# A change to a kernel

A Trainium2 kernel in raw Bass. Each change is traced through the code before it is run; then its result is given, and at the end why.

## The inputs

From the reference program:

~~~python
D_MODEL = 2048
BATCH = 1
SEQ = 256
DEPTH = 1
GRID_W = 64
CTX_LEN = 256
EPS = 1e-6
CONV_DIM = D_MODEL // 2
CONV_WIDTH = 31
SGU_DIM = D_MODEL // 2
SGU_CHUNK = 128
SGU_GROUPS = SGU_DIM // 128
NA_HEAD_DIM = 64
NA_HEADS = (D_MODEL // 2) // NA_HEAD_DIM
NA_DIM = NA_HEADS * NA_HEAD_DIM
NA_KH = 8
NA_KW = 16
N_BRANCH = 3
D_FF = 4 * D_MODEL
Q_OFF = 2 * CONV_DIM + 2 * SGU_DIM
K_OFF = Q_OFF + NA_DIM
V_OFF = K_OFF + NA_DIM
G_OFF = V_OFF + NA_DIM
IN_DIM = G_OFF + N_BRANCH * D_MODEL
NEG_INF = -1e30
DEPTH_2 = 2
CHUNK = 64
N_META = 16
Q_BLOCK = 128
N_MIXERS = 2
RMS_EPS = 1e-6
DA_HEADS = 8
DA_HEAD_DIM = D_MODEL // (2 * DA_HEADS)
DA_V_DIM = 2 * DA_HEAD_DIM
ROPE_THETA = 500000.0
ROPE_DIM = DA_HEAD_DIM // 4
POOL_WINDOWS = (2, 4, 8, 16)
POOL_GROUPS = len(POOL_WINDOWS)
POOL_GROUP_DIM = D_MODEL // POOL_GROUPS
N_ATTN_LAYERS = (DEPTH_2 + 1) // 2
N_POOL_LAYERS = DEPTH_2 // 2
_drawn_inputs = setup_inputs
def setup_inputs(seed=0):
    out = dict(first_inputs(seed))
    for name, value in second_inputs(seed + 1).items():
        if name != "x":
            out[name + "_2"] = value
    return out
def setup_inputs(seed=0):
    import zlib
    import numpy as np
    out = dict(_drawn_inputs(seed))
    spreads = {}
    factors = {'norm1_g': 2.981,
     'b_in': 7.701,
     'conv_b': 27.21,
     'conv_ln_g': 14.56,
     'conv_ln_b': 64.0,
     'sgu_ln_g': 6.454,
     'sgu_ln_b': 25.197,
     'sgu_b': 3.323,
     'na_rpb': 6.906,
     'b_o': 27.452,
     'b_ff1': 19.225,
     'b_ff2': 26.368,
     'attn_lambda_q1_2': 8.0,
     'norm2_g': 3.82}
    for name, (base, spread) in spreads.items():
        noise = np.random.default_rng([zlib.crc32(name.encode()), seed]).standard_normal(out[name].shape)
        drawn = base * np.exp(spread * noise) if base else spread * noise
        out[name] = jnp.asarray(drawn.astype(out[name].dtype))
    for name, factor in factors.items():
        out[name] = (out[name] * factor).astype(out[name].dtype)
    return out
~~~

## The kernel

This version passes the check below. Parts that the changes do not touch are left out, as marked.

~~~python
from contextlib import ExitStack
import numpy as np
import concourse.bass as bass
from concourse import mybir
F32 = mybir.dt.float32
F32R = mybir.dt.float32r
ALU = mybir.AluOpType
ACT = mybir.ActivationFunctionType
AX = mybir.AxisListType
D = 2048
T = 256
NM = 16
L = T + NM
LP = 288
KU = 8
NRAW = 4
NSPLIT = 5
# ... lines 18 to 21 left out
NSTART = 64 + NLEAD
MODS = (8, 9, 10, 11, 16, 17, 18, 19, 12, 13, 14, 15, 20, 21, 22, 23)
FIRST = 64 - 8 * len(WHOLE) + NLEAD
NEXTRA = 5
RAWS = 6
# ... lines 27 to 57 left out
class Count:
    def __init__(self, sem):
        self.sem, self.n = sem, 0
    def up(self):
        self.n += 1
        return self.sem, 1
# ... lines 64 to 66 left out
class Ticks:
# ... lines 68 to 72 left out
    def tick(self):
        for task in list(self.active):
            if next(task, Ticks) is Ticks:
# ... lines 76 to 123 left out
        for _ in range(1 + i % 2 if kv <= i < q else i % 3 < 2 if q <= i < glu else
                       i % 2 if sgu <= i < ff1 else i >= ff1 and i % 5 < 3):
# ... lines 126 to 147 left out
    at, n = [], 0
# ... lines 149 to 154 left out
def split_times(plan):
    act, dve, later = {FIRST - 1: []}, {FIRST - 1: []}, []
    place, use, done = NSTART, NSTART, set()
    n = sum(name != "mod" for name, _, _ in plan[NSTART:])
    def ahead(j, limit):
        nonlocal place
# ... lines 161 to 167 left out
    done.update(later[:AHEAD - 1])
    del later[:AHEAD - 1]
    for j in range(FIRST, FIRST + n):
# ... lines 171 to 177 left out
        done.update(dve[j])
        while use not in done:
            dve[j].append(later[0])
            done.add(later.pop(0))
        use += 1
    return act, dve
def build(nc, ar, out_d):
    ctx = ExitStack()
    with ctx:
        def sem(name):
# ... lines 188 to 199 left out
        for i in range(2):
            under.append(sb(f"under{i}", [128, 12, T], F32, over))
            extra.append(sb(f"raw{NRAW + i}", [128, KU * 128], F32, over))
# ... lines 203 to 207 left out
        raws = [sb(f"raw{i}", [128, KU * 128]) for i in range(NRAW)]
        his, los = [], []
        for i in range(NSPLIT):
            his.append(sb(f"hi{i}", [128, KU, 128], F32R))
            los.append(sb(f"lo{i}", [128, KU, 128], F32R))
        sb("after", [128, 128])
# ... lines 214 to 225 left out
        for i in range(2):
            extra.append(sb(f"raw{NRAW + 2 + i}", [128, KU * 128], F32, first, "right"))
# ... lines 228 to 237 left out
        extra.append(sb(f"raw{NRAW + 4}", [128, KU * 128], F32, first))
# ... lines 239 to 292 left out
        one = cst[:, C_ONE:C_ONE + 1]
# ... lines 294 to 297 left out
        def cols(name, n, at=0):
# ... lines 299 to 306 left out
        s_vec, s_cst, s_x, s_meta, s_ctx, s_ws, s_bs, s_out = (
            sem(f"s_{n}") for n in ("vec", "cst", "x", "meta", "ctx", "ws", "bs", "out"))
        s_raw = [sem(f"s_raw{i}") for i in range(NRAW + NEXTRA)]
        s_rpb = [sem(f"s_rpb{i}") for i in range(2)]
        s_dve, s_act = sem("s_dve_chain"), sem("s_act_chain")
        s_hi, s_lo, s_unit, s_mod, s_modt, s_modv = (
            sem(f"s_{n}") for n in ("hi", "lo", "unit", "mod", "modt", "modv"))
        s_sq, s_add, s_mean, s_root, s_row = (sem(f"s_{n}") for n in ("sq", "add", "mean", "root", "row"))
        s_rt, s_rb, s_ah = sem("rt"), sem("rb"), sem("ah")
        s_tanh, s_silu, s_lamp, s_lam, s_lame, s_setup = (
            sem(f"s_{n}") for n in ("tanh", "silu", "lamp", "lam", "lame", "setup"))
        s_m0p, s_m0e, s_m0t, s_m0v, s_mx, s_hx, s_lx, s_cs, s_sqx = (
            sem(f"s_{n}") for n in ("m0p", "m0e", "m0t", "m0v", "mx", "hx", "lx", "cs", "sqx"))
        s_k, s_vf, s_vt, s_vtok, s_q, s_mask, s_qk, s_bias, s_max, s_exp, s_pn, s_ptr, s_pta, s_ptv, s_av, s_na = (
            sem(f"s_{n}") for n in ("k", "vf", "vt", "vtok", "q", "mask", "qk", "bias", "max", "exp", "pn", "ptr",
                                    "pta", "ptv", "av", "na"))
        s_ge, s_gm, s_gt, s_gd, s_sgv, s_xc, s_xn, s_vn = (
            sem(f"s_{n}") for n in ("ge", "gm", "gt", "gd", "sgv", "xc", "xn", "vn"))
        s_ga, s_gb, s_u, s_cv, s_cn, s_ct, s_cy = (sem(f"s_{n}") for n in ("ga", "gb", "u", "cv", "cn", "ct", "cy"))
        s_vnt, s_vq, s_sp, s_sy, s_sx, s_bh, s_bl = (sem(f"s_{n}") for n in ("vnt", "vq", "sp", "sy", "sx", "bh", "bl"))
        s_gate, s_br, s_madd, s_mix, s_yh, s_yl, s_wo, s_h, s_al, s_sh, s_shl = (
            sem(f"s_{n}") for n in ("gate", "br", "madd", "mix", "yh", "yl", "wo", "h", "al", "sh", "shl"))
        s_f1, s_fr, s_fh, s_fl, s_f2, s_fx, s_m1, s_m2, s_m3, s_m4, s_m5, s_l1, s_fin = (
            sem(f"s_{n}") for n in ("f1", "fr", "fh", "fl", "f2", "fx", "m1", "m2", "m3", "m4", "m5", "l1", "fin"))
        s_cp, s_si, s_st, s_sd, s_rope, s_vkt, s_vk, s_dq, s_dm, s_de, s_aa, s_att, s_at, s_amt, s_am = (
            sem(f"s_{n}") for n in ("cp", "si", "st", "sd", "rope", "vkt", "vk", "dq", "dm", "de", "aa", "att", "at",
                                    "amt", "am"))
        s_nx, s_nh, s_nl = (sem(f"s_{n}") for n in ("nx", "nh", "nl"))
        s_o, s_on, s_oy, s_ow, s_z, s_p1, s_px, s_ph, s_grp, s_gx, s_gh = (
            sem(f"s_{n}") for n in ("o", "on", "oy", "ow", "z", "p1", "px", "ph", "grp", "gx", "gh"))
# ... lines 337 to 341 left out
        raw_at, load_no, before, loads, last = [], [], [], [0] * (NRAW + NEXTRA), {}
# ... lines 343 to 374 left out
        def _(e):
            nxt = 0
            def block_in():
                nonlocal nxt
# ... lines 379 to 381 left out
                src = ar["w_mod"][m, h] if name in ("mod", "mod0", "mods") else ar[name][m, h]
                if before[nxt] is not None:
                    e.wait_ge(*raw_free[before[nxt]])
                e.dma_start(raws[raw_at[nxt]][:, :], src).then_inc(s_raw[raw_at[nxt]], 16)
                nxt += 1
            def bias_in(h):
                for half in range(2):
                    src = bass.AP(rel.tensor, rel.offset + (h * 15 + 5 - half) * 128, [[1, 64], [128, 6], [1, 64]])
                    e.dma_start(Bt[h % 2][64 * half:64 * half + 64, :, :], src).then_inc(s_rpb[h % 2], 16)
            unit = FIRST - 1
            def units(n):
                nonlocal unit
                for _ in range(n):
                    unit += 1
                    for _ in dve_at[unit]:
                        block_in()
            e.dma_start(vec[:, :], ar["vec"]).then_inc(s_vec, 16)
            for _ in range(3):
                block_in()
            e.dma_start(cst[:, :], ar["cst"]).then_inc(s_cst, 16)
            block_in()
            e.dma_start(H[:, :, NM:L], ar["x"]).then_inc(s_x, 16)
            for _ in range(4):
                block_in()
            e.dma_start(ctxv, ar["ctx"]).then_inc(s_ctx, 16)
            for _ in range(NSTART + NRAW + len(dve_at[FIRST - 1]) - 8):
                block_in()
            units(32 - NLEAD)
            e.dma_start(H[:, :, 0:NM], ar["meta"]).then_inc(s_meta, 16)
            e.wait_ge(s_vtok, 8)
            for h in range(2):
                bias_in(h)
            for n in range(38):
                units(1)
                u = n - 3
                if 0 <= u < 32 and u % 2 and 1 <= u // 2 < 15:
                    h = u // 2 + 1
                    e.wait_ge(s_bias, 2 * (h - 2) + 2)
                    bias_in(h)
            units(26)
            e.wait_ge(s_na, 16)
            e.dma_start(WS, ar["sgu_w"]).then_inc(s_ws, 16)
            e.dma_start(BSr, ar["sgu_b"].partition_broadcast(128)).then_inc(s_bs, 16)
            units(len(place_of) - unit - 1)
            for n, (k0, k1) in enumerate(zip((0, *LAST), LAST)):
                e.wait_ge(s_fin, n + 1)
                e.dma_start(out_d[:, k0:k1, :], Z[:, k0:k1, 0:T]).then_inc(s_out, 16)
            e.wait_ge(s_out, 16 * len(LAST))
        @block.tensor
        def _(e):
            ticks = Ticks()
            spawn, tick, finish = ticks.spawn, ticks.tick, ticks.finish
            bank = [Bank(p) for p in acc]
            s0, s1, tb, xb = Bank(S0), Bank(S1), Bank(TB), Bank(XB)
            unit_at, tile_at = -1, 0
            def opened(b):
                if b.free is not None:
                    e.wait_ge(*b.free)
                return b
            def unit(b, k0, parts, start, stop, ready=None):
                nonlocal unit_at
                unit_at += 1
                j = unit_at
                for nb in mod_ends(j):
                    spawn(mod_turn(nb))
                hi, lo = his[j % NSPLIT], los[j % NSPLIT]
                e.wait_ge(s_hi, j + 1)
                for k in range(KU):
                    if ready is not None:
                        ready(k0 + k)
                    many = len(parts(0)) > 1
                    for i, (xh, xl, o) in enumerate(parts(k0 + k)):
                        e.matmul(b.ap[:, o], hi[:, k, :], xh, start=start and k + i == 0, stop=False,
                                 skip_group_check=many)
                        e.matmul(b.ap[:, o], hi[:, k, :], xl, start=False, stop=False, skip_group_check=many)
                        if k + i == 0:
                            e.wait_ge(s_lo, j + 1)
                        mm = e.matmul(b.ap[:, o], los[j % NSPLIT][:, k, :], xh, start=False,
                                      stop=stop and k == KU - 1, skip_group_check=many)
                mm.then_inc(s_unit, 1)
                tick()
            def gemm(parts, free, n=2, ready=None):
                nonlocal tile_at
                b = opened(bank[tile_at % 4])
                tile_at += 1
                for i in range(n):
                    unit(b, KU * i, parts, i == 0, i == n - 1, ready)
                b.free = free
            def units_together(bs, k0, parts, start, stop, ready):
                nonlocal unit_at
                j0 = unit_at + 1
                unit_at += len(bs)
                for k in range(KU):
                    ready(k0 + k)
                    (xh, xl, o), = parts(k0 + k)
                    for i, b in enumerate(bs):
                        hi, lo = his[(j0 + i) % NSPLIT], los[(j0 + i) % NSPLIT]
                        if k == 0:
                            e.wait_ge(s_hi, j0 + i + 1)
                        e.matmul(b.ap[:, o], hi[:, k, :], xh, start=start and k == 0, stop=False)
                        e.matmul(b.ap[:, o], hi[:, k, :], xl, start=False, stop=False)
                        if k == 0:
                            e.wait_ge(s_lo, j0 + i + 1)
                        mm = e.matmul(b.ap[:, o], lo[:, k, :], xh, start=False, stop=stop and k == KU - 1)
                        if k == KU - 1:
                            mm.then_inc(s_unit, 1)
                for _ in bs:
                    tick()
            def gemm_lead(parts, frees, ready, out=None, joint=(0, 0)):
                nonlocal tile_at
                bs = [bank[(tile_at + i) % 4] for i in range(4)]
                tile_at += 4
                for i in range(2):
                    if joint[i]:
                        if i == 0:
                            for b in bs[:joint[i]]:
                                opened(b)
                        units_together(bs[:joint[i]], KU * i, parts, i == 0, i == 1, ready)
                    for m, b in enumerate(bs):
                        if m >= joint[i]:
                            if i == 0:
                                opened(b)
                            unit(b, KU * i, parts, i == 0, i == 1, ready)
                        if i == 1:
                            b.free = frees(m)
                            if out is not None:
                                spawn(out(m))
            def mean(key, n, total=ssum, last=None):
                opened(xb)
                e.wait_ge(s_add, last)
                e.matmul(XB[:, 0:n], ones[:, :], sumv(total, n), start=True, stop=True).then_inc(s_mean, 1)
                xb.free = (s_root, MEAN[key] + 1) if key != "s2" else (s_l1, 1)
            def turned_mean(key, n, last, i):
                opened(xb)
                e.wait_ge(s_add, last)
                for c, t in enumerate(CHUNKS[n]):
                    e.matmul(XB[:, MCOL + c:MCOL + c + 1], ssum[:, t:t + 128], ones[:, 0:1], start=(c == 0),
                             stop=False, skip_group_check=True)
                e.wait_ge(s_sq, i + 1)
                for c, t in enumerate(CHUNKS[n]):
                    t -= L - n
                    mm = e.matmul(XB[:, MCOL + c:MCOL + c + 1], sqr[i % 2][:, max(t, 0):max(t, 0) + 128],
                                  ones[:, 0:1], start=False, stop=True, skip_group_check=True)
                mm.then_inc(s_mean, 1)
            def turned_back(n, times, free):
                e.wait_ge(s_rt, times)
                c1 = 0
                for c, t in enumerate(CHUNKS[n]):
                    c0, c1 = c1, t + 128 - (L - n)
                    mm = e.matmul(XB[:, c0:c1], rt[:, c:c + 1].broadcast_to([128, 128]),
                                  ident[:, 128 - (c1 - c0):128], start=True, stop=True)
                mm.then_inc(s_rb, 1)
                xb.free = free
            e.wait_ge(s_setup, 1)
            e.matmul(XB[:, 0:2], ones[:, :], vt[:, LAMC:LAMC + 2], start=True, stop=True).then_inc(s_lamp, 1)
            xb.free = (s_lame, 1)
            lat = lambda k: [(A1H[:, k, :], A1L[:, k, :], slice(0, T))]
            both = lambda k: [(A1H[:, k, :], A1L[:, k, :], slice(0, T)), (CH[:, k, :], CL[:, k, :], slice(T, 2 * T))]
            def norms():
                for c, key in enumerate(("x", "ctx")):
                    for _ in range(6 - 3 * c):
                        yield
                    opened(xb)
                    for k in range(16):
                        if k % 4 == 0:
                            e.wait_ge(s_sqx, 4 * c + k // 4 + 1)
                        mm = e.matmul(XB[:, 0:T], ones[:, :], squares[4 * c + k // 4][:, k % 4, :],
                                      start=(k == 0), stop=(k == 15))
                    mm.then_inc(s_mean, 1)
                    xb.free = (s_root, MEAN[key] + 1)
                    yield
            def mod0_turn(r):
                yield
                if r < 7:
                    yield
                opened(xb)
                e.wait_ge(s_cst, 16)
                e.wait_ge(s_m0e, r + 1)
                for j in range(4):
                    mm = e.matmul(XB[:, 2 * j:2 * j + 2], mrow[r % 2][0:4, 128 * j:128 * j + 128], comb[0:4, :],
                                  start=True, stop=True)
                mm.then_inc(s_m0t, 1)
                xb.free = (s_m0v, r + 1)
                yield
            spawn(norms())
            e.wait_ge(s_silu, 1)
            e.wait_ge(s_cs, 1)
            for i in range(NSTART):
                name, nb, q = plan[i]
                if name == "w_in":
                    b = opened(bank[nb - 40])
                    unit(b, 0, both, True, False, lambda k: e.wait_ge(s_lx, 2 * k + 2))
                    tick()
                    continue
                r = MOD0.index(nb)
                b = (s0, s1)[r % 2]
                if q == 0:
                    opened(b)
                if name == "mod0":
                    e.wait_ge(*landed(i))
                    for j in range(2):
                        k = 2 * q + j
                        mm = e.matmul(b.ap[0:2, :], vt[:, SC + 2 * k:SC + 2 * k + 2],
                                      raws[raw_at[i]][:, 512 * j:512 * j + 512], start=False, stop=False,
                                      skip_group_check=True)
                    mm.then_inc(s_m0p, 1)
                else:
                    unit_at += 1
                    u = unit_at
                    for part, ready in ((his, s_hi), (los, s_lo)):
                        w = part[u % NSPLIT][:, :, :].rearrange("p k m -> p (k m)")
                        e.wait_ge(ready, u + 1)
                        for j in range(2):
                            k = 2 * q + j
                            mm = e.matmul(b.ap[:, :], CS[:, 4 * k:4 * k + 128], w[:, 512 * j:512 * j + 512],
                                          start=(q == j == 0 and part is his), stop=(q == 7 and j == 1 and part is los),
                                          skip_group_check=True)
                    mm.then_inc(s_unit, 1)
                if q == 7:
                    b.free = (s_m0e, r + 1)
                    spawn(mod0_turn(r))
                tick()
            finish(*ticks.active)
            def mod_turn(nb):
                yield
                opened(xb)
                n = MODS.index(nb) + 1
                e.wait_ge(s_mod, 8 * n)
                for j in range(4):
                    mm = e.transpose(XB[:, 128 * j:128 * j + 128], macc[n % 2][:, 128 * j:128 * j + 128], ident)
                mm.then_inc(s_modt, 1)
                xb.free = (s_modv, n)
                yield
            def v_turn(m):
                yield
                opened(tb)
                e.wait_ge(s_vf, m + 1)
                for j in range(4):
                    mm = e.transpose(TB[:, 128 * j:128 * j + 128], vf[m % 2][:, 128 * j:128 * j + 128], ident)
                mm.then_inc(s_vt, 1)
                tb.free = (s_vtok, m + 1)
                yield
            for m in range(16):
                if m < NLEAD:
                    unit(bank[m], KU, both, False, True, (lambda k: e.wait_ge(s_lx, 2 * k + 2)) if m == 0 else None)
                    bank[m].free = (s_k, m + 1)
                    tile_at = m + 1
                else:
                    gemm(both, (s_k, m + 1) if m < 8 else (s_vf, m - 7))
                if m >= 8:
                    spawn(v_turn(m - 8))
            finish(*ticks.active)
            def attend(u):
                h, qt = u // 2, u % 2
                m, rs = h // 2, slice(64 * (h % 2), 64 * (h % 2) + 64)
                s = opened((s0, s1)[u % 2])
                if u % 4 == 0:
                    e.wait_ge(s_q, m + 1)
                if u == 0:
                    e.wait_ge(s_k, 8)
                e.matmul(s.ap[:, :], Q[rs, m, 128 * qt:128 * qt + 128], KA[rs, m, :], start=True,
                         stop=True).then_inc(s_qk, 1)
                s.free = (s_exp, u + 1)
                yield
                yield
                opened(tb)
                e.wait_ge(s_pn, u + 1)
                for j in range(4):
                    mm = e.transpose(TB[:, 128 * j:128 * j + 128], Pt[u % 3][:, 128 * j:128 * j + 128], ident)
                mm.then_inc(s_ptr, 1)
                tb.free = (s_ptv, h + 1) if qt else (s_pta, h + 1)
                yield
                if not qt:
                    return
                opened(xb)
                e.wait_ge(s_pta, h + 1)
                e.wait_ge(s_ptv, h + 1)
                e.wait_ge(s_vtok, 8)
                for j in range(4):
                    mm = e.matmul(XB[rs, 0:T], VTok[:, j, 64 * h:64 * h + 64], PT[h % 2][:, j, :], start=(j == 0),
                                  stop=(j == 3))
                mm.then_inc(s_av, 1)
                xb.free = (s_na, h + 1)
                yield
# ... lines 666 to 728 left out
            br = lambda k: [(BH[:, k, :], BL[:, k, :], slice(0, T))]
            for n in range(3):
                if n == 2:
                    finish(cv)
                for m in range(16):
                    gemm(lat, (s_gate, 16 * n + m + 1), ready=sgu_rest if n == m == 0 else None)
                    ready = (lambda k, n=n: e.wait_ge(s_bl, 8 * n + k + 1)) if m == 0 else None
                    gemm(br, (s_br, 16 * n + m + 1), n=1, ready=ready)
            for _ in range(3):
                tick()
            mixed = lambda k: [(Y1H[:, k, :], Y1L[:, k, :], slice(0, T))]
            for m in range(16):
                gemm(mixed, (s_wo, m + 1), ready=(lambda k: e.wait_ge(s_yl, k + 1)) if m == 0 else None)
            shifted = lambda k: [(AH[:, k, 0:T + 2], AL[:, k, 0:T + 2], slice(0, T + 2))]
# ... lines 743 to 749 left out
            normal = lambda k: [(NH[:, k, :], NL[:, k, :], slice(0, T))]
            spawn(n2())
            for c in range(4):
# ... lines 753 to 756 left out
                for m in range(RAWS if c == 0 else 0, 16):
                    gemm(normal, (s_fr, 16 * c + m + 1),
                         ready=(lambda k: e.wait_ge(s_nl, k + 1)) if c == 0 and m == RAWS else None)
# ... lines 760 to 770 left out
            full = lambda k: [(AH[:, k, 0:L], AL[:, k, 0:L], slice(0, L))]
# ... lines 772 to 776 left out
            def diff_head(h):
# ... lines 778 to 814 left out
                for d, b in ((0, s0), (1, s1)):
                    ds = slice(128 * d, 128 * d + 128)
                    opened(b)
                    e.wait_ge(s_am, h + 1)
                    e.matmul(b.ap[:, 0:L], vk[0:16, 0, ds], AM[:, :], start=True, stop=False, skip_group_check=True)
                    e.matmul(b.ap[:, NM:L], vk[:, 1, ds], AT[:, 0:T], start=False, stop=False, skip_group_check=True)
                    e.matmul(b.ap[:, 144:L], vk[:, 2, ds], AT[:, T:384], start=False, stop=True,
                             skip_group_check=True).then_inc(s_o, 1)
# ... lines 823 to 835 left out
            for h in range(8):
                for i in range(8):
                    gemm(full, (s_cp, 6 * h + i + 1) if i < 6 else (s_si, 2 * h + i - 5),
                         ready=a_ready if h == i == 0 else None)
# ... lines 840 to 842 left out
            yfull = lambda k: [(YH[:, k, 0:L], YL[:, k, 0:L], slice(0, L))]
# ... lines 844 to 863 left out
            tail = lambda k: [(AH[:, k, NM:L], AL[:, k, NM:L], slice(0, T))]
            for m in range(16):
                gemm(tail, (s_si, 16 + m + 1))
            for g in range(4):
                for mp in range(2):
                    unit_at += 1
                    j = unit_at
                    hi, lo = his[j % NSPLIT], los[j % NSPLIT]
                    e.wait_ge(s_hi, j + 1)
                    for mi in range(2):
                        b = opened(bank[tile_at % 4])
                        tile_at += 1
                        for k in range(4):
# ... lines 877 to 879 left out
                            e.matmul(b.ap[:, 0:T], hi[:, 4 * mi + k, :], Y1H[:, kt, :], start=(k == 0), stop=False)
                            e.matmul(b.ap[:, 0:T], hi[:, 4 * mi + k, :], Y1L[:, kt, :], start=False, stop=False)
# ... lines 882 to 894 left out
        def _(e):
# ... lines 896 to 898 left out
            unit_at, n_sq, n_root = FIRST - 1, 0, 0
            def first_part(i):
# ... lines 901 to 904 left out
                e.activation(his[u % NSPLIT][:, :, :], raws[raw_at[i]][:, :].rearrange("p (k m) -> p k m", k=KU),
# ... lines 906 to 909 left out
            def units(n, more=0):
                nonlocal unit_at
                for _ in range(n):
                    unit_at += 1
                    first_parts(unit_at)
                    for _ in range(more + 1):
                        tick()
            def square(src, n, scale=1.0):
                nonlocal n_sq
# ... lines 919 to 922 left out
            def root(row, n, free=None, count=2048):
                nonlocal n_root
                if free is not None:
# ... lines 926 to 930 left out
            def turned_root(n):
                nonlocal n_root
# ... lines 933 to 965 left out
            def modulate():
                n = 0
                for g in range(4):
# ... lines 969 to 971 left out
                    for k in range(4 * g, 4 * g + 4):
                        for hi in (A1H, CH):
                            e.wait_ge(s_mx, n + 1)
                            e.activation(hi[:, k, 0:T], tmp[n % 7][:, 0:T], ACT.Copy).then_inc(s_hx, 1)
# ... lines 976 to 1039 left out
            def gelu(g, done, t, bias):
                x, u = tmp[g % 3], tmp[3 + g % 3]
                e.wait_ge(s_unit, done)
# ... lines 1043 to 1066 left out
            def layer_norm(first, second, more=0):
                nonlocal n_root
# ... lines 1069 to 1108 left out
            def conv_norm():
# ... lines 1110 to 1113 left out
                for m in range(8):
# ... lines 1115 to 1118 left out
                    e.wait_ge(own.sem, own.n)
# ... lines 1120 to 1216 left out
            def ff1_out(c, m):
# ... lines 1218 to 1224 left out
                e.wait_ge(own.sem, own.n)
# ... lines 1226 to 1270 left out
                        spawn(ff2_out(m))
                for m in range(4, 16):
                    units(2)
                    if c == 3:
                        spawn(ff2_out(m))
            def last_norm():
                nonlocal n_root
                for _ in range(3):
                    yield
                root(rows[ROW["s1"] % 2], T, (s_xc, 16))
                yield
                e.wait_ge(s_l1, 1)
                e.activation(rown[:, :], tmp[6][:, :], ACT.Sqrt, bias=eps).then_inc(s_root, 1)
                n_root += 1
                yield
            spawn(last_norm())
            def diff_head(h):
                vk = VK[h % 2]
                yield
                e.wait_ge(s_vkt, h + 1)
                if h > 1:
                    e.wait_ge(s_o, 2 * (h - 1))
                e.activation(vk[:, 1:3, :], TB[:, :].rearrange("p (j c) -> p j c", j=2), ACT.Copy)
                e.activation(vk[0:16, 0, :], XB[0:16, 0:256], ACT.Copy).then_inc(s_vk, 1)
                yield
                for i, (nq, nk) in enumerate(((128, L), (128, 144), (16, 16))):
                    t = 3 * h + i
                    for s_ in range(2):
                        e.wait_ge(s_dm, 2 * t + s_ + 1)
                        if t > 1 and s_ == 0:
                            e.wait_ge(s_aa, t - 1)
                        e.activation(EE[t % 2][0:nq, s_, 0:nk], SS[s_][0:nq, 0:nk], ACT.Exp, scale=SCALE2,
                                     bias=st4[t % 6][0:nq, s_:s_ + 1],
                                     accum_out=st4[t % 6][0:nq, 2 + s_:3 + s_]).then_inc(s_de, 1)
                    yield
                    yield
                e.wait_ge(s_att, h + 1)
                if h > 0:
                    e.wait_ge(s_o, 2 * h)
                e.activation(AT, TB[:, 0:384], ACT.Copy).then_inc(s_at, 1)
                e.wait_ge(s_amt, h + 1)
                e.activation(AM[:, :], XB[0:16, 0:L], ACT.Copy).then_inc(s_am, 1)
                yield
                for d in range(2):
                    e.wait_ge(s_o, 2 * h + d + 1)
                    if h > 0 and d == 0:
                        e.wait_ge(s_ow, 2 * h)
                    e.activation(ON[:, d, :], SS[d][:, 0:L], ACT.Copy).then_inc(s_on, 1)
                    e.wait_ge(s_on, 2 * h + d + 1)
                    square(ON[:, d, :], L)
                yield
                root(rows[(ROW["on"] + h) % 2], L, (s_cn, 8) if h == 0 else (s_row, 3) if h == 1 else (s_oy, 2 * h - 2),
                     256)
                yield
                for d in range(2):
                    e.wait_ge(s_oy, 2 * h + d + 1)
                    if h == d == 0:
                        e.wait_ge(s_unit, used["w_ff2", 15, 3])
                    e.activation(YH[:, 2 * h + d, 0:L], ON[:, d, :], ACT.Copy).then_inc(s_yh, 1)
                yield
            def silu(i):
                x, y = tmp[i % 2], tmp[2 + i % 2]
                while n_root < (MEAN["s2"] if i < 16 else MEAN["pin"]) + 1:
                    yield
                yield
                e.wait_ge(s_si, i + 1)
                e.activation(x[:, 0:L if i < 16 else T], y[:, 0:L if i < 16 else T], ACT.Tanh,
                             scale=0.5).then_inc(s_st, 1)
                yield
                yield
            heads = []
            def head_runner():
                for h in range(8):
                    while h not in heads:
                        yield
                    yield from diff_head(h)
            hr = spawn(head_runner())
            for h in range(8):
                for i in range(8):
                    units(1)
                    units(1, 3 if h == i == 0 else 0)
                    if i > 5:
                        spawn(silu(2 * h + i - 6))
                    if i == 5:
                        tick()
                        heads.append(h)
            def z_out(i, m, n, done):
                e.wait_ge(s_unit, done)
                if i == 0:
                    e.wait_ge(s_ow, 16)
                elif i == 16:
                    e.wait_ge(s_h, 48)
                square(acc[m % 4][:, 0:n], n)
                e.activation(Z[:, m, 0:n], acc[m % 4][:, 0:n], ACT.Identity,
                             scale=col("post_g", i)).then_inc(s_z, 1)
                yield
            units(4)
            while hr in ticks.active:
                tick()
            for m in range(16):
                units(1 if m < 4 else 2)
                spawn(z_out(m, m, L, used["w_aout", m, 0]))
            unit_at += 1
            first_parts(unit_at)
            finish(*ticks.active)
            turned_root(L)
            unit_at += 1
            first_parts(unit_at)
# ... lines 1379 to 1409 left out
            for _ in range(2):
                unit_at += 1
                first_parts(unit_at)
# ... lines 1413 to 1433 left out
        def _(e):
# ... lines 1435 to 1437 left out
            unit_at, n_mod = FIRST - 1, 0
            def done():
                e.wait_ge(own.sem, own.n)
            def mod_out(nb):
# ... lines 1442 to 1444 left out
                done()
# ... lines 1446 to 1448 left out
            def second_part(i):
                u = number_at[i]
                e.wait_ge(s_hi, u + 1)
                e.tensor_tensor(los[u % NSPLIT][:, :, :], raws[raw_at[i]][:, :].rearrange("p (k m) -> p k m", k=KU),
                                his[u % NSPLIT][:, :, :].bitcast(F32), ALU.subtract).then_inc(s_lo, 1)
            def second_parts(j):
                nonlocal n_mod
                for i in dve_at[j]:
                    name, nb, q = plan[i]
                    raw = raws[raw_at[i]]
                    if name == "mod":
# ... lines 1460 to 1471 left out
                        done()
# ... lines 1473 to 1480 left out
            def units(n, more=0):
                nonlocal unit_at
                for _ in range(n):
                    unit_at += 1
                    second_parts(unit_at)
# ... lines 1486 to 1493 left out
            done()
# ... lines 1495 to 1500 left out
            done()
# ... lines 1502 to 1508 left out
            done()
# ... lines 1510 to 1516 left out
            def norms():
                for key, src, dst in (("x", H[:, :, NM:L], XS), ("ctx", ctxv, ctxv)):
# ... lines 1519 to 1523 left out
                    row_made = own.n
                    yield
                    for k in range(16):
                        if k == 0:
                            e.wait_ge(own.sem, row_made)
# ... lines 1529 to 1544 left out
            def modulate():
                n = n_low = 0
                def low(k):
                    nonlocal n_low
                    for hi, lo in ((A1H, A1L), (CH, CL)):
                        e.wait_ge(s_hx, n_low + 1)
                        e.tensor_tensor(lo[:, k, 0:T], tmp[n_low % 7][:, 0:T], hi[:, k, 0:T].bitcast(F32),
                                        ALU.subtract).then_inc(s_lx, 1)
                        n_low += 1
                for g in range(4):
# ... lines 1555 to 1562 left out
                    done()
# ... lines 1564 to 1599 left out
            def attend(u):
                h, qt = u // 2, u % 2
                s, sc, rs = SS[u % 2], st4[u % 6], slice(64 * (h % 2), 64 * (h % 2) + 64)
# ... lines 1603 to 1611 left out
                done()
# ... lines 1613 to 1630 left out
            def gelu(g, dst):
# ... lines 1632 to 1635 left out
                done()
# ... lines 1637 to 1655 left out
            def layer_norm(first, second, more=0):
# ... lines 1657 to 1669 left out
                done()
# ... lines 1671 to 1696 left out
            def convolve():
                t = n = 0
                for m in range(8):
                    while m not in glued:
                        yield
                    for w in range(31):
# ... lines 1703 to 1709 left out
                        else:
                            done()
# ... lines 1712 to 1824 left out
            def n2():
# ... lines 1826 to 1829 left out
                done()
# ... lines 1831 to 1849 left out
            def ff1_out(c, m):
# ... lines 1851 to 1857 left out
                if i < RAWS:
                    e.tensor_tensor(x[:, 0:T], b[:, 0:T], rown[:, 0:T], ALU.mult).then_inc(*own.up())
                    e.tensor_tensor(sc[:, 0:1], b[:, T:T + 1], col("b_ff1", i), ALU.add).then_inc(s_f1, 1)
                    done()
# ... lines 1862 to 1915 left out
            def last_norm():
# ... lines 1917 to 1921 left out
                done()
                e.wait_ge(s_mean, MEAN["s2"] + 1)
                e.tensor_tensor(y[:, NM:L], XB[:, NM:L], s1[:, 0:T], ALU.mult).then_inc(*own.up())
                done()
# ... lines 1926 to 1930 left out
                done()
                e.tensor_tensor(rown[:, NM:L], rown[:, NM:L], s1[:, 0:T], ALU.mult).then_inc(*own.up())
                done()
# ... lines 1934 to 1943 left out
            cosb, sinb = (cst[0:32, c:c + L].unsqueeze(1).broadcast_to([32, 4, L]) for c in (C_COS, C_SIN))
            swap = [(j + 16) % 32 for j in range(32)]
            def diff_head(h):
                r32 = QK[h % 2][0:32, :, :]
                e.wait_ge(s_cp, 6 * h + 6)
                if h > 0:
                    e.wait_ge(s_rope, h)
                e.stream_shuffle(SW[:, :, :], r32, swap).then_inc(*own.up())
                done()
                e.tensor_tensor(SW[:, :, :], SW[:, :, :], sinb, ALU.mult).then_inc(*own.up())
                done()
                e.tensor_tensor(r32, r32, cosb, ALU.mult).then_inc(*own.up())
                yield
                done()
                e.tensor_tensor(r32, r32, SW[:, :, :], ALU.add).then_inc(s_rope, 1)
                yield
                at = 0
                for i, (nq, nk) in enumerate(((128, L), (128, 144), (16, 16))):
                    t = 3 * h + i
                    sc, ee = st4[t % 6], EE[t % 2]
                    for s_ in range(2):
                        b = SS[s_]
                        e.wait_ge(s_dq, 2 * t + s_ + 1)
                        if nq == 128:
                            e.memset(b[0:64, nk - 64:nk], NEG).then_inc(*own.up())
                            done()
                        e.reduce_max(sc[0:nq, s_:s_ + 1], b[0:nq, 0:nk], AX.X, negate=True).then_inc(*own.up())
                        done()
                        e.tensor_scalar(sc[0:nq, s_:s_ + 1], sc[0:nq, s_:s_ + 1], SCALE2, None,
                                        ALU.mult).then_inc(s_dm, 1)
                    yield
                    e.wait_ge(s_de, 2 * t + 2)
                    e.reciprocal(sc[0:nq, 2:4], sc[0:nq, 2:4]).then_inc(*own.up())
                    done()
                    e.tensor_tensor(sc[0:nq, 3:4], sc[0:nq, 3:4], vt[0:nq, LAMC:LAMC + 1],
                                    ALU.mult).then_inc(*own.up())
                    done()
                    e.tensor_scalar(ee[0:nq, 1, 0:nk], ee[0:nq, 1, 0:nk], sc[0:nq, 3:4], None,
                                    ALU.mult).then_inc(*own.up())
                    done()
                    if h > 0 and i == 0:
                        e.wait_ge(s_amt, h)
                    e.scalar_tensor_tensor(out=AA[0:nq, at:at + nk], in0=ee[0:nq, 0, 0:nk], scalar=sc[0:nq, 2:3],
                                           in1=ee[0:nq, 1, 0:nk], op0=ALU.mult, op1=ALU.subtract).then_inc(s_aa, 1)
                    at += nk
                    yield
                yield
                yield
                e.wait_ge(s_root, MEAN["on"] + h + 1)
                r = rows[(ROW["on"] + h) % 2]
                e.reciprocal(r[:, 0:L], r[:, 0:L]).then_inc(*own.up())
                row_made = own.n
                yield
                for d in range(2):
                    e.wait_ge(own.sem, row_made)
                    e.tensor_tensor(ON[:, d, :], ON[:, d, :], r[:, 0:L], ALU.mult).then_inc(*own.up())
                    done()
                    e.wait_ge(s_sd, 2 * h + d + 1)
                    e.scalar_tensor_tensor(out=ON[:, d, :], in0=ON[:, d, :], scalar=vt[:, SG + d:SG + d + 1],
                                           in1=GS[h % 2][:, d, :], op0=ALU.mult, op1=ALU.mult).then_inc(s_oy, 1)
                    e.wait_ge(s_yh, 16 + 2 * h + d + 1)
                    e.tensor_tensor(YL[:, 2 * h + d, 0:L], ON[:, d, :], YH[:, 2 * h + d, 0:L].bitcast(F32),
                                    ALU.subtract).then_inc(s_ow, 1)
                yield
            def copy_out(h, i):
                m = (16, 17, 0, 1, 32, 33)[i] + 2 * h
                dst = QK[h % 2][:, (2, 3, 0, 1)[i], :] if i < 4 else VF[h % 2][:, i - 4, :]
                while "ain" not in have:
                    yield
                e.wait_ge(s_unit, used["w_ain", m, 0])
                if h > 1 and i == 0:
                    e.wait_ge(s_dq, 6 * (h - 1))
                if h > 1 and i == 4:
                    e.wait_ge(s_vkt, h - 1)
                e.tensor_tensor(dst, acc[i % 4][:, 0:L], rown[:, 0:L], ALU.mult).then_inc(s_cp, 1)
                yield
            def silu(i, t, done_at, n, c0, dst, key):
                x, y = tmp[i % 2], tmp[2 + i % 2]
                while key not in have:
                    yield
                e.wait_ge(s_unit, done_at)
                if i == 16:
                    e.wait_ge(s_al, 64)
                if i > 1:
                    e.wait_ge(s_sd, i - 1)
                e.tensor_tensor(y[:, 0:n], acc[t % 4][:, 0:n], rown[:, c0:c0 + n], ALU.mult).then_inc(s_si, 1)
                yield
                yield
                e.wait_ge(s_st, i + 1)
                e.scalar_tensor_tensor(out=dst, in0=x[:, 0:n], scalar=1.0, in1=y[:, 0:n], op0=ALU.add,
                                       op1=ALU.mult).then_inc(s_sd, 1)
                yield
            heads = []
            def head_runner():
                for h in range(8):
                    while h not in heads:
                        yield
                    yield from diff_head(h)
            spawn(last_norm())
            hr = spawn(head_runner())
            for h in range(8):
                for i in range(8):
                    units(1)
                    units(1, 3 if h == i == 0 else 0)
                    if i < 6:
                        spawn(copy_out(h, i))
                    else:
                        spawn(silu(2 * h + i - 6, i, used["w_ain", 42 + i + 2 * h, 0], L, 0, GS[h % 2][:, i - 6, :],
                                   "ain"))
                    if i == 5:
                        tick()
                        heads.append(h)
            units(5)
# ... lines 2057 to 2076 left out
            def onto():
                scaled(0)
                for k in range(16):
                    if 0 < k < 15:
                        scaled(k + 1)
                    e.wait_ge(own.sem, scaled_at[k])
# ... lines 2083 to 2095 left out
                done()
                have.add("pin")
            for _ in range(2):
                unit_at += 1
                second_parts(unit_at)
# ... lines 2101 to 2104 left out
            def pool_out(m):
# ... lines 2106 to 2115 left out
                for i in range(m // 4 + 1):
                    dst, lo = (u1, x)[i % 2], 2 * w - 1
                    e.tensor_tensor(dst[:, lo:L], src[:, lo:L], src[:, lo - w:L - w], ALU.add).then_inc(*own.up())
                    done()
# ... lines 2120 to 2159 left out
            def scaled_group(k0, k1):
                e.tensor_tensor(Z[:, k0:k1, 0:T], Z[:, k0:k1, 0:T],
                                XB[:, 0:T].unsqueeze(1).broadcast_to([128, k1 - k0, T]), ALU.mult).then_inc(*own.up())
                return own.n
            made = scaled_group(0, LAST[0])
            for k0, k1, k2 in zip((0, *LAST), LAST, (*LAST[1:], None)):
                then = scaled_group(k1, k2) if k2 else None
                e.wait_ge(own.sem, made)
                e.tensor_tensor(Z[:, k0:k1, 0:T], Z[:, k0:k1, 0:T], H[:, k0:k1, NM:L], ALU.add).then_inc(s_fin, 1)
                made = then
        @block.gpsimd
        def _(e):
# ... lines 2172 to 2174 left out
            def add(first, src, n, total=ssum):
                nonlocal n_add
                dst = sumv(total, n)
                if first is not None:
# ... lines 2179 to 2184 left out
            def add_square(first, n, total=ssum):
                nonlocal n_sq
# ... lines 2187 to 2238 left out
def _units(w):
    k, m = w.shape
    return w.reshape(k // 1024, KU, 128, m // 128, 128).transpose(3, 0, 2, 1, 4).reshape(m // 128, k // 1024, 128, 1024)
# ... lines 2242 to 2259 left out
def laid_out(inputs):
    a = {k: np.asarray(v) for k, v in inputs.items()}
    parts = {
# ... lines 2263 to 2270 left out
    vec = np.concatenate([_columns(parts[n]) for n, _ in VECS], 1)
# ... lines 2272 to 2305 left out
~~~

## The check

Each version is built for the chip and then run in the instruction-level simulator with its race detector on. The run must end, and the outputs must be finite and agree with the reference within bounds. A version can fail by a data race, a semaphore race, a deadlock, NaN or inf, wrong values, a read of memory that it has not written, or a refusal by the build. The simulator fills memory that was never written with NaN and refuses most reads of bytes that still belong to an earlier tile.

## Change 1, to the kernel above

~~~diff
--- before.py
+++ after.py
@@ -433,14 +433,22 @@
             spawn, tick, finish = ticks.spawn, ticks.tick, ticks.finish
             bank = [Bank(p) for p in acc]
             s0, s1, tb, xb = Bank(S0), Bank(S1), Bank(TB), Bank(XB)
-            unit_at, tile_at = -1, 0
+            unit_at, tile_at, broken = -1, 0, False
             def opened(b):
                 if b.free is not None:
                     e.wait_ge(*b.free)
                 return b
-            def unit(b, k0, parts, start, stop, ready=None):
-                nonlocal unit_at
+            def by_rows(y, w, x, start, stop, skip_group_check):
+                for r in (slice(0, 64), slice(64, 128)):
+                    e.matmul(y, w[r, :], x[r, :], start=start and r.start == 0, stop=False,
+                             skip_group_check=skip_group_check)
+            def whole(y, w, x, start, stop, skip_group_check):
+                e.matmul(y, w, x, start=start, stop=stop, skip_group_check=skip_group_check)
+            def unit(b, k0, parts, start, stop, ready=None, settle=False):
+                nonlocal unit_at, broken
                 unit_at += 1
+                apart = 0 if broken else KU - 1 if settle else KU
+                broken = False
                 j = unit_at
                 for nb in mod_ends(j):
                     spawn(mod_turn(nb))
@@ -451,8 +459,8 @@
                         ready(k0 + k)
                     many = len(parts(0)) > 1
                     for i, (xh, xl, o) in enumerate(parts(k0 + k)):
-                        e.matmul(b.ap[:, o], hi[:, k, :], xh, start=start and k + i == 0, stop=False,
-                                 skip_group_check=many)
+                        (by_rows if k == apart and i == 0 else whole)(b.ap[:, o], hi[:, k, :], xh, start and k + i == 0,
+                                                                      False, many)
                         e.matmul(b.ap[:, o], hi[:, k, :], xl, start=False, stop=False, skip_group_check=many)
                         if k + i == 0:
                             e.wait_ge(s_lo, j + 1)
@@ -465,7 +473,7 @@
                 b = opened(bank[tile_at % 4])
                 tile_at += 1
                 for i in range(n):
-                    unit(b, KU * i, parts, i == 0, i == n - 1, ready)
+                    unit(b, KU * i, parts, i == 0, i == n - 1, ready, ready is not None and i == n - 1)
                 b.free = free
             def units_together(bs, k0, parts, start, stop, ready):
                 nonlocal unit_at
@@ -501,16 +509,18 @@
                         if m >= joint[i]:
                             if i == 0:
                                 opened(b)
-                            unit(b, KU * i, parts, i == 0, i == 1, ready)
+                            unit(b, KU * i, parts, i == 0, i == 1, ready, i == 1 and m == 3)
                         if i == 1:
                             b.free = frees(m)
                             if out is not None:
                                 spawn(out(m))
             def mean(key, n, total=ssum, last=None):
+                nonlocal broken
                 opened(xb)
                 e.wait_ge(s_add, last)
                 e.matmul(XB[:, 0:n], ones[:, :], sumv(total, n), start=True, stop=True).then_inc(s_mean, 1)
                 xb.free = (s_root, MEAN[key] + 1) if key != "s2" else (s_l1, 1)
+                broken = True
             def turned_mean(key, n, last, i):
                 opened(xb)
                 e.wait_ge(s_add, last)
@@ -603,6 +613,7 @@
                 tick()
             finish(*ticks.active)
             def mod_turn(nb):
+                nonlocal broken
                 yield
                 opened(xb)
                 n = MODS.index(nb) + 1
@@ -610,6 +621,7 @@
                 for j in range(4):
                     mm = e.transpose(XB[:, 128 * j:128 * j + 128], macc[n % 2][:, 128 * j:128 * j + 128], ident)
                 mm.then_inc(s_modt, 1)
+                broken = True
                 xb.free = (s_modv, n)
                 yield
             def v_turn(m):
~~~

### Trace

1. The hunks, in diff order.
   - Hunk 1: TensorE gets a Python flag `broken`, and helpers `by_rows` (two matmuls, rows 0-63 and 64-127, into the same `y`) and `whole`. `unit` gets `settle`, and `apart` picks one k.
   - Hunk 2: the first of the three products at `k == apart and i == 0` goes through `by_rows`. It touches bank `b`, `hi` and `xh`.
   - Hunk 3: `gemm` passes `ready is not None and i == n - 1` as `settle`.
   - Hunk 4: `gemm_lead` passes `i == 1 and m == 3` as `settle`, and `mean` sets `broken = True`.
   - Hunks 5 and 6: `mod_turn` declares and sets `broken`.
   - No semaphore, buffer or shape is added.

2. Python scoping and calls. `broken` is a local of the tensor function `_`. `unit`, `mean` and `mod_turn` each declare it nonlocal, and all are nested in `_`. The call passes `(b.ap[:, o], hi[:, k, :], xh, start and k + i == 0, False, many)`, which is six positional arguments matching six parameters in both helpers. The names resolve.

3. When a split occurs. `apart = 0 if broken else KU - 1 if settle else KU`. With KU = 8, the value 8 is never reached by k in 0..7, so a plain unit is unchanged. A unit after `mean` or `mod_turn` splits k=0, and a settling unit splits k=7.
   - First trips: for `m < NLEAD`, `unit(bank[m], KU, both, False, True, ...)` has `settle` False. It stays whole unless a `mod_turn` ran before it, and `mod_ends` is left out.
   - A middle trip: `gemm(br, ..., n=1, ready=ready)` at m=0 has `ready` set and i = 0 = n-1, so `settle` is True. It splits at k=7, or at k=0 if `broken`. Either way one split is issued.
   - A later trip: the `gemm(mixed, ...)` of m=0 settles in its second unit.
   - So splits are certain on every build.

4. Is the accumulation arithmetic preserved? For k=0 with `start` True, the first half carries `start=start and r.start == 0`, which is True, and the second half carries False. The Trainium skill says a matmul with `first_mm` clears the bits of its bank and quadrants and overwrites, and a later one adds where the bits are set. The halves contract partitions 0-63 and 64-127, so their sum is the old product. For k=7, both carry start False. `stop` was already False on this product, and the last `los` matmul keeps `stop`. With the halves taken in order, the value is the same up to rounding.

5. Operands. `w[r, :]` is 64 partitions by 128 columns of `hi[:, k, :]`, and `x[r, :]` is 64 partitions of the moving tile. In `br` that tile is `BH[:, k, :]`, a two-dimensional view. The starts 0 and 64 are legal row positions, and both operands start together. The output stays on partitions 0-127 and at most 512 columns, within one bank. The operands have legal forms.

6. Data readiness. The two halves read the same `hi` and `xh` bytes as the whole one did, after the same `e.wait_ge(s_hi, j + 1)` and the same `ready(k0 + k)`. The end of the unit still signals by `mm.then_inc(s_unit, 1)` on the last full matmul. No read moves earlier. Semaphore totals are unchanged, because the halves carry no increment; waits on `s_unit`, `s_hi` and `s_lo` therefore keep their values, and no new deadlock appears.

7. Are the two halves ordered against each other as writers of one bank? The loop in `by_rows` is `for r in (slice(0, 64), slice(64, 128)): e.matmul(y, w[r, :], x[r, :], ...)`. The first occupies array rows 0-63, the second rows 64-127. Both have 128 output columns on partitions 0-127, so both cover all four quadrants of the same bank at the same columns. No wait, no semaphore and no other instruction stands between them. The Trainium skill on the TensorE page says matmuls whose operands lie in distinct row groups run concurrently, with starts about 4 ns apart. Issue order therefore does not separate their writes. With 256 columns each streams about 107 ns warm, so the two overlap for nearly the whole stream.

8. What does an overlap do? The Trainium skill on the PSUM page says different row tiles cannot access the same PSUM bank at the same time, that software must synchronise them, and that two TensorE writes from different row tiles of one tiling mode into one bank and quadrant raise the collision error at four or more columns. Here the mode is the same (two 64-row halves), the bank and quadrants are the same, and the columns number 256 or more.

9. Does in-order completion close it? The TensorE page says matmuls start and complete in program order. That orders the ends, but two streams started 4 ns apart still write the bank in the same interval. The suspicion stays open.

10. Contrast with the neighbours. The xl product before the split (from k-1) and the one after it use all 128 rows, so they share array rows with each half and cannot run beside it in disjoint row groups. `attend` uses 64-row operands `Q[rs, m, ...]`, but consecutive units alternate S0 and S1, and reuse of one bank passes `opened(s)`, which waits on `s_exp`. `vk[0:16, 0, ds]` is followed in its bank by full-row matmuls, which overlap its rows. In the printed code, only the new pair places disjoint row tiles in one bank with nothing between.

11. Other hunks. `units_together` leaves `broken` as it stands, so the flag carries to the next `unit`; this only moves where a split falls. The `mean` and `mod_turn` flags change no instruction of their own. These places give no further fault.

12. Weighing. The values, flags, operands and semaphores hold. The remaining fault is the unordered pair of row tiles in one accumulator bank, met at the first split and certain to be issued. Whether the race detector models row tiles within one engine is the doubt; if it does not, the sums would agree and the version would pass. The expected failure is a PSUM bank conflict between the two halves.

Verdict before the run: it fails with a data race (chance of passing: 27 in 100).

### Result

The version failed with a data race.

~~~text
PsumBankConflict: PSUM bank conflict (core 0): PE WRITE(ps1) and the earlier PE WRITE(ps1) both use PSUM bank 1, partitions 0-31, and nothing orders them: the earlier instruction is PE instruction #822 and engine PE is only synchronized with PE instructions through #673. PSUM collision: two Tensor Engine matmuls from different row tiles (stationary operands at SBUF partitions 0 and 64, tiling mode 64x128) write the same PSUM bank quadrant (partitions 0-127 and 0-127) without ordering. The PE array runs different row tiles of one tiling mode concurrently; on trn2 this is NRT error 1004 (PSUM_COLLISION) at 4 or more fp32 columns per matmul and silently wrong sums at 1-2 columns.
Prior Instruction I-3152 :  PE Matmult wait:S[s_hi]>=60 out=[dt.float32@ps1_set:[[512, 128], [1, 256]]] in=[dt.float32r@AH_set+2048:[[4608, 64], [1, 256]], dt.float32r@hi4_set:[[1024, 64], [1, 128]]] start_tensor_calc=False stop_tensor_calc=False tile_size=(64, 128) tile_position=(0, 0) 
Current Instruction I-3153 :  PE Matmult out=[dt.float32@ps1_set:[[512, 128], [1, 256]]] in=[dt.float32r@AH_set+296960:[[4608, 64], [1, 256]], dt.float32r@hi4_set+65536:[[1024, 64], [1, 128]]] start_tensor_calc=False stop_tensor_calc=False tile_size=(64, 128) tile_position=(64, 0) 
~~~

## Trying a fix

Steps 7 and 8 found this. I-3152 and I-3153 are the two halves from `by_rows`: `hi4` at partitions 0 and 64, tiling 64x128, both writing `ps1` bank 1. PE is synchronized only through #673, before #822, so each half needs a completion wait on the earlier one.

~~~diff
--- before.py
+++ after.py
@@ -314,4 +314,5 @@
         s_sq, s_add, s_mean, s_root, s_row = (sem(f"s_{n}") for n in ("sq", "add", "mean", "root", "row"))
         s_rt, s_rb, s_ah = sem("rt"), sem("rb"), sem("ah")
+        s_halves = sem("s_halves")
         s_tanh, s_silu, s_lamp, s_lam, s_lame, s_setup = (
             sem(f"s_{n}") for n in ("tanh", "silu", "lamp", "lam", "lame", "setup"))
@@ -435,4 +436,5 @@
             s0, s1, tb, xb = Bank(S0), Bank(S1), Bank(TB), Bank(XB)
             unit_at, tile_at, broken = -1, 0, False
+            halves = Count(s_halves)
             def opened(b):
                 if b.free is not None:
@@ -441,6 +443,8 @@
             def by_rows(y, w, x, start, stop, skip_group_check):
                 for r in (slice(0, 64), slice(64, 128)):
+                    if halves.n:
+                        e.wait_ge(halves.sem, halves.n)
                     e.matmul(y, w[r, :], x[r, :], start=start and r.start == 0, stop=False,
-                             skip_group_check=skip_group_check)
+                             skip_group_check=skip_group_check).then_inc(*halves.up())
             def whole(y, w, x, start, stop, skip_group_check):
                 e.matmul(y, w, x, start=start, stop=stop, skip_group_check=skip_group_check)
~~~

Each half waits for the completion of the half issued before it, so row tiles cannot overlap within a split or between two splits of one bank. Every wait counts increments already issued on the same engine, so it cannot deadlock. One semaphore is added; the printed ones number about 141 against the 256 on the core, of which some are reserved. The sums keep their terms. The remaining risk is a fault in left-out code, or a rounding bound. Chance of passing: 88 in 100.

The patched version passed the check.

The run confirms that ordering the halves ends the conflict and that the sums stay within bounds; the patched version was not run on a chip. It cures the fault and keeps every split, giving up the overlap of the two halves. It adds more order than needed: a first half also waits for the previous split's second half, even when that wrote another bank. No run tested that wait alone. The printed code shows no other place to mend.

## Why change 1 failed

The rule comes from the PSUM page of the Trainium skill: different row tiles may not access one PSUM bank at the same time, and software must synchronise them, since issue order does not. Before the change these products used all 128 rows, so no two were disjoint row tiles. A chip would be harmed too: the page measures error 1004 at four or more columns per matmul.

The trace in hindsight. Steps 7 and 8 decided it. Step 10 has a false detail: "The xl product before the split (from k-1)". The product issued last for k-1 is `los[j % NSPLIT][:, k, :]` with `xh`, and the reported split is at k = 0, where no k-1 exists within the unit. Its conclusion about the full-row neighbours survives. The doubt in step 12, whether the detector models row tiles inside one engine, is settled: it does. Step 3 left the first split unplaced because `mod_ends` is left out; the run shows the reported one at k = 0, so `broken` chose it. The patched version passed, so the check found no second fault behind this one.

To carry over. When a full-row matmul is split by contraction rows into one accumulator bank, check whether the pieces occupy disjoint row tiles. Queue order on TensorE does not keep their writes to that bank apart when they are different row tiles of one tiling mode.
